# A change to a kernel

A Trainium2 kernel in raw Bass. Each change is traced through the code before it is run; then its result is given, and at the end why.

## The inputs

From the reference program:

~~~python
D_MODEL = 2048
BATCH = 1
SEQ = 256
DEPTH = 1
N_MIXERS = 2
HEAD_DIM = 128
GDN_QK_HEADS = D_MODEL // HEAD_DIM
GDN_V_HEADS = 2 * GDN_QK_HEADS
GDN_CONV = 4
GDN_CHUNK = 64
GDN_DQK = GDN_QK_HEADS * HEAD_DIM
GDN_DV = GDN_V_HEADS * HEAD_DIM
GDN_CONV_CH = 2 * GDN_DQK + GDN_DV
GDN_IN = GDN_CONV_CH + GDN_DV + 2 * GDN_V_HEADS
NSA_Q_HEADS = D_MODEL // HEAD_DIM
NSA_KV_HEADS = NSA_Q_HEADS // 4
NSA_GROUP = NSA_Q_HEADS // NSA_KV_HEADS
N_BRANCH = 3
CMP_LEN = 32
CMP_STRIDE = 16
SLC_LEN = 64
SLC_TOP = 16
WINDOW = 512
NSA_QBLOCK = 64
NSA_DQ = NSA_Q_HEADS * HEAD_DIM
NSA_DKV = NSA_KV_HEADS * HEAD_DIM
NSA_IN = NSA_DQ + 6 * NSA_DKV + NSA_Q_HEADS * N_BRANCH
_FF_RAW = -(-8 * D_MODEL // 3)
D_FF = -(-_FF_RAW // 256) * 256
ROPE_THETA = 10000.0
POS_OFFSET_MAX = 32768
LN_EPS = 1e-5
NORM_EPS = 1e-6
ALPHA_DN = (2 * DEPTH) ** 0.25
BETA_DN = (8 * DEPTH) ** -0.25
CHUNK = 64
CONV_WIDTH = D_MODEL
CONV_K = 3
SSM_WIDTH = D_MODEL // 2
SSM_GROUP = 16
SSM_STATE = 64
def setup_inputs(seed=0):
    out = dict(first_inputs(seed))
    for name, value in second_inputs(seed + 1).items():
        if name != "x":
            out[name + "_2"] = value
    return out
def setup_inputs(seed=0):
    import zlib
    import numpy as np
    out = dict(_drawn_inputs(seed))
    spreads = {}
    factors = {'mod_b': 4.884,
     'ln_b': 3.617,
     'gdn_norm_w': 3.353,
     'norm_g_2': 5.887,
     'a_re_2': 64.0,
     'a_im_2': 64.0,
     'log_dt_2': 64.0,
     'b_re_2': 64.0,
     'b_im_2': 64.0,
     'c_re_2': 64.0,
     'c_im_2': 64.0,
     'b_glu_2': 200.0,
     'final_g_2': 22.039,
     'd_skip_2': 4.817,
     'w_glu_2': 7.005,
     'w_out_b_2': 4.262}
    for name, (base, spread) in spreads.items():
        noise = np.random.default_rng([zlib.crc32(name.encode()), seed]).standard_normal(out[name].shape)
        drawn = base * np.exp(spread * noise) if base else spread * noise
        out[name] = __import__('jax').numpy.asarray(drawn.astype(out[name].dtype))
    for name, factor in factors.items():
        out[name] = (out[name] * factor).astype(out[name].dtype)
    return out
~~~

## The kernel

This version passes the check below. Parts that the changes do not touch are left out, as marked.

~~~python
import math
from contextlib import ExitStack
import concourse.bass as bass
import concourse.mybir as mybir
F32 = mybir.dt.float32
F32R = mybir.dt.float32r
ALU = mybir.AluOpType
ACT = mybir.ActivationFunctionType
P = 128
T = 256
TT = T // P
D = 2048
KD = D // P
NH = 32
NQK = 16
NIT = NQK // 2
VH = 4
# ... lines 18 to 24 left out
LEVELS = (2, 4, 8, 16, 32)
BIG = -1.0e30
V_MODB, V_C, V_FG = 0, 96, 112
V_LNG, V_LNB, V_NG, V_CW2 = 128, 160, 192, 208
V_CW = 256
V_NW, V_BGLU, V_DSK = 512, 513, 521
# ... lines 31 to 50 stand in the diff
CK_HYB = CK_FD + 8
CK_MIX = CK_HYB + 32
# ... lines 53 to 69 left out
C_V, C_BG, C_CG, C_ZA, C_U, C_ZB, C_GA, C_GB = 0, 2048, 4096, 6144, 8192, 9216, 10240, 12288
MAGIC = 12582912.0
# ... lines 72 to 78 stand in the diff
MOD_SEQ = [c + 4 * i for c in range(4) for i in range(2)]
def build(nc, A, out):
    ctx = ExitStack()
    with ctx:
        def sb(name, shape, dt=F32):
            return ctx.enter_context(nc.sbuf_tensor(name, shape, dt))
        def sem(name):
            return ctx.enter_context(nc.semaphore(name))
        ident = sb("ident", [P, P])
        ones = sb("ones", [P, P])
        mneg = sb("mneg", [P, P])
# ... lines 90 to 92 left out
        identc = masks[:, 5, 0:64]
        pick2 = masks[0:2 * NH, 5, 64:64 + NH]
        vc = sb("vc", [P, 640])
        modt = sb("modt", [P, 96])
# ... lines 97 to 108 left out
        at = [0]
# ... lines 110 to 119 left out
        oT = take(NH, T)
# ... lines 121 to 123 left out
        acc = take(2, 512)
        mod_at = [at[0] + 2048 * i for i in range(3)]
        pend = take(8, T)
        zpend = take(VH, T)
        qk = take(4, T)
        vT = take(VH, T)
        zt = take(8, P)
        Xb = take(8, P)
        tb_at = at[0]
        Tb = take(8, P)
        Xc = Xb.rearrange("p a b -> p (a b)")[:, 0:512].rearrange("p (n t) -> p n t", t=64)
        Ub = take(8, P)
        Tc, Uc = (Tb.rearrange("p a b -> p (a b)")[:, 512 * i:512 * (i + 1)].rearrange("p (n t) -> p n t", t=64)
                  for i in range(2))
        sqb = Xb.rearrange("p a b -> p (a b)")
        rnb = Tb.rearrange("p a b -> p (a b)")
        db_at = at[0]
        dTb = take(8, P)
        lTb = take(8, P)
        mod_at.append(at[0])
        aTb = take(8, P)
        vtok = take(8, P)
        kg_at = at[0]
        kg0 = take(VH, P)
        vn0 = take(VH, P)
        vn1, rhs1, ob, oz = kg0, vn0, dTb, lTb
        Sb = take(VH, P)
        rowm = take(VH, P)
        msum = take(8)
        take(VH * P - 8)
        tk = take(7, NH)
        tkc = take(7, VH)
        cwc = take(4, 8)
        ssq = take(8)
        rstd = take(8)
        sel = rstd[:, 0:1]
        bT = take(T)
        aT = take(T)
        wba = arena[:, kg_at:kg_at + 1024]
        wm = [arena[:, o:o + 2048].rearrange("p (k n) -> p k n", n=512) for o in mod_at] + mw
        gx = take(4, T)
        cstage = gx[0:KD, 0, 0:P]
        alog = take(4)
# ... lines 167 to 178 left out
        o_s = [over("oh", x_at, NH, T), over("ol", arena_at, NH, T)]
        h_s = [over("hh", h_at, KD, T), over("hl", x_at, KD, T)]
        res = arena[:, A1:B1].rearrange("p (t n) -> p t n", t=TT)
        at[0] = 0
# ... lines 183 to 191 left out
        at[0] = B2
# ... lines 193 to 212 left out
        at[0] = -(-at[0] // 8) * 8
# ... lines 214 to 222 left out
        at[0] = 0
# ... lines 224 to 229 left out
        at[0] = B1
# ... lines 231 to 253 left out
        at[0] = 0
# ... lines 255 to 257 left out
        at[0] = gb_at
# ... lines 259 to 261 left out
        def slot(n):
            return 4 * (n % 2) + n // 2
        def compact(bank):
            return bank[:].rearrange("p (a c) -> p a c", a=2)[:, :, 0:256].rearrange("p a (m t) -> p a m t", t=64)
        def four(x):
            return x.rearrange("p (a m) t -> p a m t", a=2)
        def by_n(x):
            return x.rearrange("p a m t -> p m a t")
        def heads(x):
            return x.rearrange("p (m a) t -> p m a t", a=2)
        def fl(x):
            return x.rearrange("p a b -> p (a b)")
# ... lines 274 to 276 left out
        pd = [ctx.enter_context(nc.psum_tensor(f"pd{i}", [P, 1024], F32)) for i in range(2)]
# ... lines 278 to 294 left out
        s_h1, s_h2, s_h3 = sem("s_h1"), sem("s_h2"), sem("s_h3")
        s_wb1, s_wb2 = sem("s_wb1"), sem("s_wb2")
# ... lines 297 to 302 stand in the diff
        s_pe = sem("s_pe")
        s_v = sem("s_v")
        s_a = sem("s_a")
        s_g = sem("s_g")
        s_cst = sem("s_cst")
        s_p0 = sem("s_p0")
        s_a0 = sem("s_a0")
        s_v0 = sem("s_v0")
# ... lines 311 to 329 left out
        s_oh = sem("s_oh")
        s_os = sem("s_os")
        s_osv = sem("s_osv")
# ... lines 333 to 369 left out
            def link(ins):
                n[0] += 1
                ins.then_inc(own, 1)
                eng.wait_ge(own, n[0])
# ... lines 374 to 390 left out
            def mod_load(t):
                if t >= 6:
                    sp.wait_ge(s_md, t - 5)
                k, ch = 4 * (t % 4), MOD_SEQ[t // 4]
                sp.dma_start(wm[t % 6], mod_w[:, k:k + 4, ch * 512:(ch + 1) * 512]).then_inc(s_mod[t % 6], 16)
# ... lines 396 to 493 left out
        def _(pool):
            link, restart = chain(pool, s_gg)
            def mod_load(base, t):
                pool.wait_ge(s_acc, base + (t - 1))
                k = t % 4
                pool.dma_start(mw[t % 2], mod_w[:, 4 * k:4 * k + 4, bass.ds(base * 128 + (t // 4) * 512, 512)])\
                    .then_inc(s_mw[t % 2], 16)
# ... lines 501 to 507 left out
            with nc.allow_non_contiguous_dma("gate weights"):
                pool.dma_start(wba.rearrange("p (k n) -> p k n", k=KD), w_in[:, :, GB:GB + 64]).then_inc(s_wba, 16)
                pool.dma_start(alog[0:NH, 0:1], A["gdn_a_log"].rearrange("a h -> h a")).then_inc(s_wba, 16)
                pool.dma_start(alog[0:NH, 1:2], A["gdn_dt_bias"].rearrange("a h -> h a")).then_inc(s_wba, 16)
            nc.gpsimd.memset(ones[:], 1.0).then_inc(s_cst, 1)
# ... lines 513 to 528 left out
            def batch(it, o_low=None):
                restart()
                rows = gcT[0:2 * NH, 0:P].unsqueeze(1).broadcast_to([2 * NH, VH, P])
                pick = pick2[:, bass.ds(it * VH, VH)].unsqueeze(2).broadcast_to([2 * NH, VH, P])
                nc.gpsimd.tensor_tensor(rowm[0:2 * NH], rows, pick, ALU.mult).then_inc(s_g, 1)
                if o_low:
                    o_low(1)
                for t in range(2):
                    mod_load(it * 8 + 32, t)
                for t in range(1, 22):
# ... lines 539 to 547 stand in the diff
                        low(it + 2, t)
            def o_low(i):
                pool.wait_ge(s_oh, i + 1)
                k = slice(4 * i, 4 * i + 4)
                flat4 = lambda x: x.rearrange("p a b -> p (a b)")
                nc.gpsimd.tensor_tensor(flat4(o_s[1][:, k, :]), flat4(oT[:, k, :]), flat4(o_s[0][:, k, :]).bitcast(F32),
                                        ALU.subtract).then_inc(s_os, 1)
# ... lines 555 to 557 left out
                low(0, t)
# ... lines 559 to 565 stand in the diff
            restart()
            pool.wait_ge(s_v, NIT * len(VO))
# ... lines 568 to 628 left out
        def _(pe):
            def tr(dst, src):
                n = src.shape[0]
                return nc.tensor.transpose(dst, src, ident[0:n, 0:n])
# ... lines 633 to 712 left out
            def ochunk(c):
                if c == 0:
                    pe.wait_ge(s_zo, NIT)
                if c == 12:
                    pe.wait_ge(s_cd, NIT * 2)
                pe.wait_ge(s_low, NIT * NCH + (c + 5))
                g, kp = c // 12, c % 12
                if c == 0:
                    pe.wait_ge(s_osv, 1)
                elif 2 <= c < 12:
                    pe.wait_ge(s_os, kp // 2)
                for h in range(TT):
                    for k in range(2):
                        for i, (x, w) in enumerate(((0, wh), (0, wl), (1, wh))):
                            m = nc.tensor.matmul(halves(pg[g])[:, h, :], o_s[x][:, 2 * kp + k, h * P:(h + 1) * P],
                                                 w[c % RING][:, k, :], skip_group_check=True,
                                                 start=(kp == 0 and k == 0 and i == 0), stop=False)
                m.then_inc(s_pk, 1)
# ... lines 731 to 741 left out
            for c in range(4):
                pe.wait_ge(s_h3, c + 1)
                m = gate_sums(c)
                if c == 3:
                    m.then_inc(s_p0, 1)
# ... lines 747 to 762 left out
                gchunk(0, 6 * c + 3)
                if c < 2:
# ... lines 765 to 775 stand in the diff
                gchunk(0, 6 * c + 5)
                if c < 2:
# ... lines 778 to 783 stand in the diff
                bp, bv, ba, bg = it * len(PEO), it * len(VO), it * len(AO), it * len(GO)
                def V(name): pe.wait_ge(s_v, bv + VO[name])
# ... lines 786 to 826 stand in the diff
                    return bank[64 * half:64 * half + 64, col:col + 64]
                def crossed(s, b, n):
                    return (b, slot(n)) if s == 2 else (n % 2, 4 * b + n // 2)
# ... lines 830 to 832 left out
                def flip_blocks(bank, src, at):
                    for n in range(8):
                        for b in range(2):
                            r = slice(64 * b, 64 * b + 64)
# ... lines 837 to 845 stand in the diff
                            m = nc.tensor.matmul(block(pd[par], n % 2, n // 2), lTb[0:64, n, 64:P], Tc[0:64, n, :],
                                                 start=True, stop=True)
                    else:
                        for b, n in each_block():
                            r = slice(64 * b, 64 * b + 64)
                            m = nc.tensor.matmul(block(pd[par], *crossed(s, b, n)), lTb[r, n, r], Tc[r, n, :],
# ... lines 852 to 864 stand in the diff
                        r = slice(64 * half, 64 * half + 64)
                        m = nc.tensor.matmul(block(pd[par], b, slot(n)), Uc[r, i, :], Xc[r, i, :], start=True, stop=True)
                    m.then_inc(s_pe, 1)
# ... lines 868 to 882 left out
                    t.then_inc(s_pe, 1)
# ... lines 884 to 888 left out
                par ^= 1
                for n in range(8):
                    r = slice(64 * (n % 2), 64 * (n % 2) + 64)
# ... lines 892 to 963 stand in the diff
                for n in range(4):
                    for k in range(2):
                        for i, (w, x) in enumerate(((wh, 0), (wh, 1), (wl, 0))):
# ... lines 967 to 1154 left out
        def _(act):
# ... lines 1156 to 1216 left out
            def gate_logs():
                act.wait_ge(s_p0, 7)
                a(gx[0:NH, 2, :], pd[0][0:NH, 512:512 + T], ACT.Sigmoid).then_inc(s_a0, 1)
# ... lines 1220 to 1223 left out
                a(bT[0:NH], bT[0:NH], ACT.Ln, bias=cst[0:NH, 3:4]).then_inc(s_a0, 1)
                a(alog[0:NH, 2:3], alog[0:NH, 0:1], ACT.Exp).then_inc(s_a0, 1)
            def gate_tokens():
                act.wait_ge(s_p0, 8)
                act.wait_ge(s_v0, V0["gc"])
                a(tk[:, 0:4, :].rearrange("p a b -> p (a b)"), pd[0][:, 512:512 + 4 * NH], ACT.Copy).then_inc(s_a0, 1)
                a(tk[:, 4, :], pd[0][:, 512 + NH:512 + 2 * NH], ACT.Exp).then_inc(s_a0, 1)
                a(tk[:, 6, :], pd[0][:, 512 + 4 * NH:512 + 5 * NH], ACT.Exp).then_inc(s_a0, 1)
            def tap(g, grp):
                if isinstance(g, int) and g == 0:
                    act.wait_ge(s_pk, 20 + 2 * grp + RING)
                else:
                    act.wait_ge(s_pk, g * NCH + (8 * (grp + 1) + RING))
                for n in range(4):
                    a(pend[:, grp * 4 + n, :], pg[grp][:, n * T:(n + 1) * T], ACT.Copy,
                      scale=cwc[:, 3, grp * 4 + n:grp * 4 + n + 1]).then_inc(s_cv, 1)
            def z_out(g):
# ... lines 1241 to 1254 stand in the diff
                def squares(n0):
# ... lines 1256 to 1281 stand in the diff
                        a(four(Uc).rearrange("p b m t -> p m b t"),
                          pd[par][:, 0:512].rearrange("p (m b t) -> p m b t", b=2, t=64), ACT.Copy).then_inc(s_a, 1)
                    else:
# ... lines 1285 to 1287 left out
                        a(Uc[0:64, 0:4, :], pd[par][0:64, 512:768].rearrange("p (n t) -> p n t", t=64), ACT.Copy)\
                            .then_inc(s_a, 1)
                    par ^= 1
# ... lines 1291 to 1320 stand in the diff
            gh(0, 22)
# ... lines 1322 to 1336 stand in the diff
                    if t < 22:
                        gh(j + 1, t + 2)
                    elif taps:
                        gh(j + 2, t - 22)
                    else:
                        act.wait_ge(s_pk, N_GDN + t - 21)
                        high(0, 0, t - 22)
                    if t == 8 and taps:
                        tap(j + 1, 0)
                    if t == 16 and taps:
                        tap(j + 1, 1)
                    if t in STEP_AT:
                        next(steps)
                for _ in steps:
                    pass
            def turn(j, more=None):
                z_out(j + 1)
# ... lines 1354 to 1362 stand in the diff
                a(wh[c % 4][:], wraw[c % 4], ACT.Copy).then_inc(s_hc, 1)
            def stream(j, per, c, n, events={}):
# ... lines 1365 to 1371 left out
            def o_high(i):
                k = slice(4 * i, 4 * i + 4)
                a(fl(o_s[0][:, k, :]), fl(oT[:, k, :]), ACT.Copy).then_inc(s_oh, 1)
# ... lines 1375 to 1382 left out
            act.wait_ge(s_v, (NIT - 1) * len(VO) + VO["og"])
            o_high(7)
            def ga1_out():
                act.wait_ge(s_pp, 1)
                a(ga1_row[:, 0:1024], pd[0][:], ACT.Copy, bias=1.0)
                a(ga1_row[:, 1024:D], pd[1][:], ACT.Copy, bias=1.0).then_inc(s_ap, 1)
# ... lines 1389 to 1520 left out
        def _(dve):
# ... lines 1522 to 1539 left out
            def hidden_low(c):
                dve.wait_ge(s_h2, c + 1)
                x4, h4, l4 = (b[:, 4 * c:4 * c + 4, :].rearrange("p a b -> p (a b)") for b in (xT, h_s[0], h_s[1]))
# ... lines 1543 to 1547 left out
            def mod_half(base, t, half):
                if half == 0:
                    dve.wait_ge(s_mw[t % 2], base * 8 + (16 * (t // 2 + 1) - 8 * 32))
                for k in range(2 * half, 2 * half + 2):
                    kk = (t % 4) * 4 + k
                    dst = acc[:, (t // 4) % 2, :]
                    if kk == 0:
                        m = v.tensor_scalar(dst, mw[t % 2][:, k, :], condt[:, kk:kk + 1], None, ALU.mult)
                    else:
                        m = stt(out=dst, in0=mw[t % 2][:, k, :], scalar=condt[:, kk:kk + 1], in1=dst,
                                op0=ALU.mult, op1=ALU.add)
                    if k < 3:
                        link(m)
                if half == 1:
                    m.then_inc(s_acc, 1)
                    dve.wait_ge(s_acc, base + t + 1)
# ... lines 1564 to 1576 left out
            def taps(g):
# ... lines 1578 to 1580 left out
            taps(0).then_inc(s_v0, 1)
# ... lines 1582 to 1591 left out
            for c in range(4):
# ... lines 1593 to 1606 left out
                else:
# ... lines 1608 to 1627 stand in the diff
                        dve.wait_ge(s_cv, g * 8 + 4 * grp + 4)
                    for n in range(4):
                        tile = grp * 4 + n
                        m = stt(out=pend[:, tile, sh:T], in0=pg[grp][:, n * T:(n + 1) * T - sh],
                                scalar=cwc[:, 3 - sh, tile:tile + 1], in1=pend[:, tile, sh:T],
                                op0=ALU.mult, op1=ALU.add)
                    if sh < 3:
                        link(m)
# ... lines 1636 to 1641 stand in the diff
                def Ac(name): dve.wait_ge(s_a, ba + AO0 + AO[name])
# ... lines 1643 to 1651 stand in the diff
                else:
                    dve.sem_inc(s_v, 1)
                Ac("rn")
                done(v.tensor_tensor(qk.rearrange("p a b -> p (a b)"), qk.rearrange("p a b -> p (a b)"), rnb, ALU.mult))
                PEw("rows")
# ... lines 1657 to 1663 stand in the diff
                PEw("gram")
                Ac("exp")
# ... lines 1666 to 1672 stand in the diff
                for b in range(2):
# ... lines 1674 to 1688 stand in the diff
                                         msk[s][:, 0:64].unsqueeze(1).unsqueeze(1).broadcast_to([P, 2, 4, 64]), ALU.mult))
                    par ^= 1
# ... lines 1691 to 1696 left out
                PEw("x64")
# ... lines 1698 to 1760 stand in the diff
            def stream(j, per, c, n, events={}):
# ... lines 1762 to 1765 left out
                        events[t]()
            def used(j, per, c):
                dve.wait_ge(s_ck, j * per + (c + 5))
            dve.sem_inc(s_lc, 4)
            dve.wait_ge(s_oh, 1)
# ... lines 1771 to 1777 stand in the diff
            low(0, 0, 1)
            finish(NIT - 1)
            low(0, 0, 2)
# ... lines 1781 to 1787 stand in the diff
                link(v.tensor_scalar(sc2p, modt[:, 4 * KD:5 * KD], 1.0, None, ALU.add))
# ... lines 1789 to 1818 left out
            def exp(o, x):
# ... lines 1820 to 2107 left out
~~~

## The check

Each version is built for the chip and then run in the instruction-level simulator with its race detector on. The run must end, and the outputs must be finite and agree with the reference within bounds. A version can fail by a data race, a semaphore race, a deadlock, NaN or inf, wrong values, a read of memory that it has not written, or a refusal by the build. The simulator fills memory that was never written with NaN and refuses most reads of bytes that still belong to an earlier tile. The race detector takes semaphore waits and drains, with what follows from them, as order. Queue order serves between TensorE's matmuls and transposes, except in the row-tile case below; on another engine it does not order a compute instruction's write after an earlier compute instruction's read, whatever the distance. It also counts as data races, when nothing orders them, two engines on one PSUM bank and 32-partition quadrant, reads included; two matmuls from different row tiles of one tiling mode into one bank and quadrant; and two Pool instructions in which different Q7 cores both read or both write the same 16 partitions, the cores being counted from each operand's start partition. A wait on an engine's compute instruction covers its earlier compute instructions. Most reads of SBUF or PSUM bytes last written under another tensor's name are refused, padding included.

## Change 1, to the kernel above

~~~diff
--- before.py
+++ after.py
@@ -31,20 +31,19 @@
 V_ROWS = (128, 128, 128, 128, 17)
 def order(*names):
     return {n: i + 1 for i, n in enumerate(names)}
-PEO = order("ssq", "rows", "vtok", "gram", "ktok", "t2", "x2", "tx2", "u2", "x4", "tx4", "u4", "x8",
-            "tx8", "u8", "x16", "tx16", "u16", "x32", "tx32", "u32", "x64", "ux64", "v0", "s", "o0", "r",
-            "qs", "v1", "o1", "mod", "otr")
-VO = order("scal", "qkn", "dt", "lt", "u2", "at", *[f"{a}{s}" for s in LEVELS for a in ("x", "t")],
-           "x64", "u64", "o0", "rhs1", "o1", "oz", "on", "og", "modt")
-AO = order("rn", "exp", "vtok", "kg", "t2", *[f"u{s}" for s in LEVELS], "v0", "s", "qs", "v1",
-           "rstd", "qkv", "z")
+PEO = order("ssq", "rows", "gram", "ktok", "t2", "x2", "tx2", "u2", "x4", "tx4", "u4", "x8",
+            "tx8", "u8", "x16", "tx16", "u16", "x32", "tx32", "u32", "x64", "ux64", "v0", "md0", "s", "o0", "r",
+            "qs", "v1", "o1", "md1")
+VO = order("scal", "qkn", "dt", "lt", "lm", "at", "tc", "uc", *[f"{a}{s}" for s in LEVELS for a in ("x", "t")],
+           "x64", "u64", "md0", "o0", "rhs1", "o1", "oz", "md1", "on", "og")
+AO = order("rn", "exp", "kg", "vtok", "z", *[f"u{s}" for s in LEVELS], "v0", "s", "qs", "v1", "qkv", "rstd")
 GO = order("rowm")
 LN_QSCALE = -0.5 * math.log(128.0)
 N_VEC = 12
 NCH = 24
 N_GDN = NCH * (NIT + 1)
 RING = 3
-PAUSE = (1, 4)
+PAUSE = (3, 4, 23)
 CK_FF = 40
 CK_FB = CK_FF + 16
 CK_FD = CK_FB + 24 * (KF // 4 - 1)
@@ -72,7 +71,7 @@
 LN2_HI = 0.693359375
 LN2_LO = math.log(2.0) - LN2_HI
 TURN = (6.28125, 0.0019350051879882812, 2 * math.pi - 6.28125 - 0.0019350051879882812)
-AO0 = 2
+AO0 = 1
 N_CST = 1 + 4 + 1 + 1 + 6
 A0 = {"cond": 1, "vec": 3, "x0": 4, "x3": 7, "beta": 8, "sp": 10, "tok": 13}
 V0 = {"cw": 1, "gc": 2, "tok": 3}
@@ -297,6 +296,7 @@
         s_cd = sem("s_cd")
         s_qk = sem("s_qk")
         s_sq1 = sem("s_sq1")
+        s_ot = sem("s_ot")
         s_zo = sem("s_zo")
         s_cv = sem("s_cv")
         s_acc = sem("s_acc")
@@ -539,9 +539,7 @@
                     if o_low and t < 6:
                         o_low(t + 1)
                     low(it + 1, t + 2)
-                    if t == 4:
-                        mod_load(it * 8 + 32, 2)
-                    if t >= 8 and t % 2 == 0 and t <= 16:
+                    if t >= 6 and t % 2 == 0 and t <= 16:
                         mod_load(it * 8 + 32, t // 2 - 1)
                 if not o_low:
                     for t in range(RING):
@@ -559,7 +557,7 @@
             for t in range(RING):
                 low(1, t)
             pool.wait_ge(s_md, 32)
-            pool.wait_ge(s_v0, V0["tok"])
+            pool.wait_ge(s_v0, V0["gc"])
             with pool.Fori(0, NIT - 1) as j:
                 batch(j)
             batch(NIT - 1, o_low)
@@ -765,11 +763,6 @@
                     mod_part(8 * c + 14)
                 elif c == 2:
                     mod_cols(7)
-                else:
-                    pe.wait_ge(s_v0, V0["gc"])
-                    for t, (row, w) in enumerate(((3, 0), (3, 1), (2, 0), (2, 1), (0, 0))):
-                        m = tr(pd[0][:, 512 + t * NH:512 + (t + 1) * NH], gx[0:NH, row, w * P:(w + 1) * P])
-                    m.then_inc(s_p0, 1)
                 gchunk(0, 6 * c + 4)
                 if c < 2:
                     mod_part(8 * c + 15)
@@ -778,6 +771,10 @@
                     mod_cols(2 * c + 3)
                     for t in range(8 * c + 16, 8 * c + 19):
                         mod_part(t)
+            pe.wait_ge(s_v0, V0["gc"])
+            for t, (row, w) in enumerate(((3, 0), (3, 1), (2, 0), (2, 1), (0, 0))):
+                m = tr(pd[0][:, 512 + t * NH:512 + (t + 1) * NH], gx[0:NH, row, w * P:(w + 1) * P])
+            m.then_inc(s_p0, 1)
             def pdv(i):
                 return pd[i][:].rearrange("p (c h t) -> p c h t", c=TT, h=VH)
             def delta(it):
@@ -786,41 +783,41 @@
                 def Ac(name): pe.wait_ge(s_a, ba + AO0 + AO[name])
                 pe.wait_ge(s_sq1, it + 1)
                 if it:
-                    pe.wait_ge(s_v, bv - len(VO) + VO["og"])
+                    pe.wait_ge(s_v, bv - len(VO) + VO["md1"])
+                else:
+                    pe.wait_ge(s_a0, A0["tok"])
                 for n in range(2):
                     m = nc.tensor.matmul(pd[0][:, n * 512:(n + 1) * 512], ones[:], sqb[:, n * 512:(n + 1) * 512],
                                          start=True, stop=True)
                 m.then_inc(s_pe, 1)
-                pe.wait_ge(s_v, bv)
+                yield
+                Ac("rn")
                 pe.wait_ge(s_g, bg + GO["rowm"])
                 for n in range(2):
                     r = slice(NH * n, NH * (n + 1))
-                    m = nc.tensor.matmul(pd[1][:, n * 512:(n + 1) * 512], ones[r, :],
+                    m = nc.tensor.matmul(pd[0][:, n * 512:(n + 1) * 512], ones[r, :],
                                          rowm[r].rearrange("p a b -> p (a b)"), start=True, stop=True)
                 m.then_inc(s_pe, 1)
                 yield
-                Ac("rn")
-                for c in range(TT):
-                    for h in range(VH):
-                        m = tr(pdv(0)[:, c, h], vT[:, h, c * P:(c + 1) * P])
-                m.then_inc(s_pe, 1)
-                yield
                 V("qkn")
-                Ac("vtok")
+                if it:
+                    pe.wait_ge(s_v, bv)
                 for w in range(2):
                     for c in range(TT):
                         for h in range(2):
-                            m = nc.tensor.matmul(pd[0][:, w * 512 + (c * 2 + h) * P:w * 512 + (c * 2 + h + 1) * P],
+                            m = nc.tensor.matmul(pd[1][:, w * 512 + (c * 2 + h) * P:w * 512 + (c * 2 + h + 1) * P],
                                                  qk[:, 2 + h, c * P:(c + 1) * P],
                                                  qk[:, (2 if w == 0 else 0) + h, c * P:(c + 1) * P],
                                                  start=True, stop=True)
                 m.then_inc(s_pe, 1)
                 V("dt")
                 for h in range(2):
-                    m = tr(pd[1][:, h * P:(h + 1) * P], qk[:, 2 + h, 0:P])
+                    tr(pd[0][:, h * P:(h + 1) * P], qk[:, 2 + h, 0:P])
+                for h in range(VH):
+                    m = tr(pd[0][:, 512 + h * P:512 + (h + 1) * P], vT[:, h, 0:P])
                 m.then_inc(s_pe, 1)
                 yield
-                V("u2")
+                V("lm")
                 Ac("kg")
                 def block(bank, half, i):
                     col = 512 * (i // 4) + 64 * (i % 4)
@@ -837,9 +834,13 @@
                             m = nc.tensor.matmul(block(bank, b, slot(n)), src[r, at(n), :], ident[r, r],
                                                  start=True, stop=True)
                     return m
-                flip_blocks(pd[1], Uc, slot).then_inc(s_pe, 1)
-                yield
-                par = 0
+                flip_blocks(pd[0], Uc, slot)
+                for h in range(VH):
+                    col = 512 * (h // 2) + 256 + P * (h % 2)
+                    m = tr(pd[0][:, col:col + P], vT[:, h, P:T])
+                m.then_inc(s_pe, 1)
+                yield
+                par = 1
                 def x_step(s):
                     if s == 64:
                         for n in range(8):
@@ -852,13 +853,16 @@
                                                  start=True, stop=True)
                     m.then_inc(s_pe, 1)
                 V("at")
-                Ac("t2")
+                V("tc")
                 x_step(2)
                 yield
                 for s in LEVELS:
                     V(f"x{s}")
                     if s > 2:
                         Ac(f"u{s // 2}")
+                    else:
+                        V("uc")
+                        Ac("vtok")
                     par ^= 1
                     for b, n in each_block():
                         half, i = crossed(s, b, n)
@@ -892,72 +896,74 @@
                     u = Ub[r, n, 64:P] if n % 2 else Uc[r, n // 2, :]
                     m = nc.tensor.matmul(block(pd[par], 0, slot(n)), Xc[r, n // 2, :], u, start=True, stop=True)
                 m.then_inc(s_pe, 1)
-                assert par == 0
+                assert par == 1
                 yield
                 V("u64")
+                def mod_flip(i):
+                    pe.wait_ge(s_acc, it * 8 + 36 + 4 * i)
+                    for q in range(4):
+                        m = tr(pd[0][:, 512 + q * P:512 + (q + 1) * P], acc[:, i, q * P:(q + 1) * P])
+                    m.then_inc(s_pe, 1)
                 for h in range(VH):
-                    m = nc.tensor.matmul(pd[1][:, h * P:(h + 1) * P], Ub[:, h, :], vtok[:, h, :], start=True, stop=True)
+                    m = nc.tensor.matmul(pd[0][:, h * P:(h + 1) * P], Ub[:, h, :], vtok[:, h, :], start=True, stop=True)
                 m.then_inc(s_pe, 1)
+                mod_flip(0)
                 yield
                 Ac("v0")
                 for h in range(VH):
-                    m = nc.tensor.matmul(pd[0][:, h * P:(h + 1) * P], kg0[:, h, :], vn0[:, h, :], start=True, stop=True)
+                    m = nc.tensor.matmul(pd[1][:, h * P:(h + 1) * P], kg0[:, h, :], vn0[:, h, :], start=True, stop=True)
                 m.then_inc(s_pe, 1)
                 for h in range(VH):
-                    m = nc.tensor.matmul(pd[0][:, 512 + h * P:512 + (h + 1) * P], aTb[:, h, :], vn0[:, h, :],
+                    m = nc.tensor.matmul(pd[1][:, 512 + h * P:512 + (h + 1) * P], aTb[:, h, :], vn0[:, h, :],
                                          start=True, stop=True)
                 m.then_inc(s_pe, 1)
                 yield
                 Ac("s")
                 for h in range(VH):
-                    m = nc.tensor.matmul(pd[1][:, h * P:(h + 1) * P], qk[:, 2 + h // 2, P:T], Sb[:, h, :],
+                    m = nc.tensor.matmul(pd[0][:, h * P:(h + 1) * P], qk[:, 2 + h // 2, P:T], Sb[:, h, :],
                                          start=True, stop=True)
                 m.then_inc(s_pe, 1)
+                V("md0")
                 for h in range(VH):
-                    m = nc.tensor.matmul(pd[1][:, 512 + h * P:512 + (h + 1) * P], qk[:, h // 2, P:T], Sb[:, h, :],
+                    m = nc.tensor.matmul(pd[0][:, 512 + h * P:512 + (h + 1) * P], qk[:, h // 2, P:T], Sb[:, h, :],
                                          start=True, stop=True)
                 m.then_inc(s_pe, 1)
                 yield
                 V("rhs1")
                 for h in range(VH):
-                    m = nc.tensor.matmul(pd[0][:, h * P:(h + 1) * P], Ub[:, VH + h, :], rhs1[:, h, :],
+                    m = nc.tensor.matmul(pd[1][:, h * P:(h + 1) * P], Ub[:, VH + h, :], rhs1[:, h, :],
                                          start=True, stop=True)
                 m.then_inc(s_pe, 1)
                 yield
                 Ac("v1")
                 Ac("qs")
                 for h in range(VH):
-                    m = nc.tensor.matmul(pd[1][:, h * P:(h + 1) * P], aTb[:, VH + h, :], vn1[:, h, :],
+                    m = nc.tensor.matmul(pd[0][:, h * P:(h + 1) * P], aTb[:, VH + h, :], vn1[:, h, :],
                                          start=True, stop=True)
                 m.then_inc(s_pe, 1)
-                yield
-                V("o1")
-                pe.wait_ge(s_acc, it * 8 + 40)
-                for q in range(8):
-                    m = tr(pd[1][:, q * P:(q + 1) * P], acc[:, q // 4, (q % 4) * P:(q % 4 + 1) * P])
-                m.then_inc(s_pe, 1)
+                mod_flip(1)
                 yield
                 V("on")
                 for c in range(TT):
                     for h in range(VH):
-                        m = tr(pdv(0)[:, c, h], oz[:, c * VH + h, :])
-                m.then_inc(s_pe, 1)
-                yield
-            def beside(steps, project):
+                        m = tr(pdv(1)[:, c, h], oz[:, c * VH + h, :])
+                m.then_inc(s_ot, 1)
+                yield
+            def beside(steps, before, project):
+                project(0)
                 next(steps)
+                if before:
+                    next(before)
                 for c in range(1, NCH):
                     project(c)
                     if c not in PAUSE:
                         next(steps)
-                for _ in steps:
-                    pass
-            gchunk(1, 0)
-            for j in range(NIT - 2):
-                beside(delta(j), lambda c: gchunk(j + 1, c))
-                gchunk(j + 2, 0)
-            beside(delta(NIT - 2), lambda c: gchunk(NIT - 1, c))
-            ochunk(0)
-            beside(delta(NIT - 1), ochunk)
+                return steps
+            steps = None
+            for j in range(NIT - 1):
+                steps = beside(delta(j), steps, lambda c: gchunk(j + 1, c))
+            steps = beside(delta(NIT - 1), steps, ochunk)
+            next(steps)
             def chunk(j, per, c, bank, act, k0, first, last):
                 pe.wait_ge(s_lc, j * per + (c + 5))
                 s = c % 4
@@ -1241,14 +1247,16 @@
                 act.wait_ge(s_pk, g * NCH + (NCH + RING))
                 a(zpend.rearrange("p a b -> p (a b)"), (pd[1] if isinstance(g, int) and g == 0 else pg[0])[:], ACT.Copy)\
                     .then_inc(s_zo, 1)
-            def silus(g):
+            def silu_qk(g):
+                act.wait_ge(s_cd, g * 2 + 1)
+                a(qk.rearrange("p a b -> p (a b)"), pend[:, 0:4, :].rearrange("p a b -> p (a b)"), ACT.Silu).then_inc(s_qk, 1)
+            def silu_v(g):
                 act.wait_ge(s_cd, g * 2 + 2)
-                a(qk.rearrange("p a b -> p (a b)"), pend[:, 0:4, :].rearrange("p a b -> p (a b)"), ACT.Silu).then_inc(s_qk, 1)
                 a(vT.rearrange("p a b -> p (a b)"), pend[:, 4:8, :].rearrange("p a b -> p (a b)"), ACT.Silu).then_inc(s_a, 1)
             def silu_z(g):
                 act.wait_ge(s_zo, g + 1)
                 a(zt.rearrange("p a b -> p (a b)"), zpend.rearrange("p a b -> p (a b)"), ACT.Silu).then_inc(s_a, 1)
-            def delta(it):
+            def delta(it, more):
                 bp, bv = it * len(PEO), it * len(VO)
                 def PEw(name): act.wait_ge(s_pe, bp + PEO[name])
                 def V(name): act.wait_ge(s_v, bv + VO[name])
@@ -1256,26 +1264,26 @@
                     for n in range(n0, n0 + VH):
                         link(a(Xb[:, n, :], ob[:, n, :], ACT.Square, accum_out=ssq[:, n:n + 1]))
                 restart()
-                nc.scalar.preload_act_table_set("natural_log_exp_and_others")
                 PEw("ssq")
                 link(a(rnb, pd[0][:], ACT.Ln, bias=cst[:, 0:1]))
                 link(a(rnb[:, 0:512], rnb[:, 0:512], ACT.Exp, scale=-0.5, bias=cst[:, 2:3]))
                 a(rnb[:, 512:1024], rnb[:, 512:1024], ACT.Exp, scale=-0.5).then_inc(s_a, 1)
+                yield
                 V("dt")
                 a(dTb.rearrange("p a b -> p (a b)"), dTb.rearrange("p a b -> p (a b)"), ACT.Exp).then_inc(s_a, 1)
                 yield
-                PEw("vtok")
-                a(vtok.rearrange("p a b -> p (a b)"), pd[0][:], ACT.Copy).then_inc(s_a, 1)
-                yield
                 PEw("ktok")
                 for h in range(VH):
-                    m = a(kg0[:, h, :], pd[1][:, (h // 2) * P:(h // 2 + 1) * P], ACT.Copy, scale=tkc[:, 6, h:h + 1])
-                m.then_inc(s_a, 1)
+                    a(kg0[:, h, :], pd[0][:, (h // 2) * P:(h // 2 + 1) * P], ACT.Copy, scale=tkc[:, 6, h:h + 1])
+                a(vtok[:, 0:VH, :].rearrange("p a b -> p (a b)"), pd[0][:, 512:1024], ACT.Copy).then_inc(s_a, 1)
                 yield
                 PEw("t2")
-                a(heads(Tc), by_n(compact(pd[1])), ACT.Copy).then_inc(s_a, 1)
-                yield
-                par = 0
+                a(vtok[:, VH:8, :].rearrange("p (a b) t -> p a (b t)", a=2),
+                  pd[0][:].rearrange("p (a c) -> p a c", a=2)[:, :, 256:512], ACT.Copy).then_inc(s_a, 1)
+                yield
+                silu_z(it)
+                yield
+                par = 1
                 for s in LEVELS:
                     PEw(f"u{s}")
                     if s < 32:
@@ -1291,30 +1299,37 @@
                     yield
                 PEw("v0")
                 for h in range(VH):
-                    m = a(vn0[:, h, :], pd[1][:, h * P:(h + 1) * P], ACT.Copy, scale=tkc[:, 2, h:h + 1])
+                    m = a(vn0[:, h, :], pd[0][:, h * P:(h + 1) * P], ACT.Copy, scale=tkc[:, 2, h:h + 1])
                 m.then_inc(s_a, 1)
                 yield
                 PEw("s")
-                a(Sb.rearrange("p a b -> p (a b)"), pd[0][:, 0:512], ACT.Copy).then_inc(s_a, 1)
+                a(Sb.rearrange("p a b -> p (a b)"), pd[1][:, 0:512], ACT.Copy).then_inc(s_a, 1)
                 yield
                 PEw("qs")
                 for h in range(VH):
-                    m = a(ob[:, VH + h, :], pd[1][:, 512 + h * P:512 + (h + 1) * P], ACT.Copy, scale=tkc[:, 4, h:h + 1])
+                    m = a(ob[:, VH + h, :], pd[0][:, 512 + h * P:512 + (h + 1) * P], ACT.Copy, scale=tkc[:, 4, h:h + 1])
                 m.then_inc(s_a, 1)
                 V("o0")
                 squares(0)
                 yield
                 PEw("v1")
                 for h in range(VH):
-                    m = a(vn1[:, h, :], pd[0][:, h * P:(h + 1) * P], ACT.Copy, scale=tkc[:, 3, h:h + 1])
+                    m = a(vn1[:, h, :], pd[1][:, h * P:(h + 1) * P], ACT.Copy, scale=tkc[:, 3, h:h + 1])
                 m.then_inc(s_a, 1)
+                if more:
+                    silu_qk(it + 1)
+                    silu_v(it + 1)
+                else:
+                    act.wait_ge(s_a, it * len(AO) + AO0 + AO["v1"])
+                    act.sem_inc(s_a, 1)
+                nc.scalar.preload_act_table_set("natural_log_exp_and_others")
                 yield
                 V("o1")
                 squares(VH)
                 link(a(rstd, ssq, ACT.Ln, scale=1.0 / P, bias=cst[:, 0:1]))
                 a(rstd, rstd, ACT.Exp, scale=-0.5).then_inc(s_a, 1)
                 yield
-            STEP_AT = (1, 3, 4, 6, 9, 11, 13, 15, 17, 19, 20, 21, 22, 23)
+            STEP_AT = (1, 2, 3, 6, 7, 9, 11, 13, 15, 17, 19, 20, 21, 22, 23)
             act.wait_ge(s_v0, V0["cw"])
             gate_logs()
             gh(0, 21)
@@ -1322,15 +1337,16 @@
             tap(0, 0)
             gh(0, 23)
             tap(0, 1)
-            gate_tokens()
+            silu_qk(0)
             gh(1, 0)
             gh(1, 1)
             z_out(0)
             gh(1, 2)
-            silus(0)
-            silu_z(0)
+            silu_v(0)
+            nc.scalar.preload_act_table_set("natural_log_exp_and_others")
+            gate_tokens()
             def beside(j, taps=True):
-                steps = delta(j)
+                steps = delta(j, taps)
                 for t in range(1, 24):
                     if t < 6 and not taps:
                         o_high(t + 1)
@@ -1354,9 +1370,6 @@
                 if more:
                     more()
                 gh(j + 2, 2)
-                silus(j + 1)
-                act.wait_ge(s_v, j * len(VO) + VO["oz"])
-                silu_z(j + 1)
             def high(j, per, c):
                 act.wait_ge(s_w[c % 4], j * (4 * per) + (W_GDN + 16 * (c // 4 + 1)))
                 act.wait_ge(s_ck, j * per + (c + 1))
@@ -1608,20 +1621,6 @@
                     for n in range(18, 21):
                         first_low(n)
             dve.wait_ge(s_cst, N_CST)
-            dve.wait_ge(s_a0, A0["sp"])
-            v.memset(Ub[64:P, :, 0:64], 0.0)
-            gxv = lambda r: gx[0:NH, r, :]
-            link(stt(out=gxv(1), in0=aT[0:NH], scalar=0.0, in1=bT[0:NH], op0=ALU.max, op1=ALU.add))
-            link(v.tensor_scalar(gxv(1), gxv(1), alog[0:NH, 2:3], -1.0, ALU.mult, ALU.mult))
-            link(v.memset(gxv(0), 1.0))
-            for c in range(TT):
-                link(v.tensor_tensor_scan(gx[0:NH, 3, c * P:(c + 1) * P], gx[0:NH, 0, c * P:(c + 1) * P],
-                                          gx[0:NH, 1, c * P:(c + 1) * P], 0.0, ALU.mult, ALU.add))
-            v.tensor_copy(gx[NH:2 * NH, 3, 0:P], gx[0:NH, 3, P:T])
-            v.tensor_scalar(gx[0:NH, 0, 0:P], gx[0:NH, 3, 0:P], -1.0, gx[0:NH, 3, P - 1:P], ALU.mult, ALU.add)\
-                .then_inc(s_v0, 1)
-            dve.wait_ge(s_a0, A0["tok"])
-            v.tensor_scalar(tk[:, 5, :], tk[:, 4, :], -1.0, None, ALU.mult).then_inc(s_v0, 1)
             def conv(g, grp):
                 for sh in range(1, 4):
                     if sh == 1:
@@ -1636,6 +1635,29 @@
                     else:
                         m.then_inc(s_cd, 1)
                     yield
+            def squares(it):
+                dve.wait_ge(s_qk, it + 1)
+                fq = qk.rearrange("p a b -> p (a b)")
+                v.tensor_tensor(sqb, fq, fq, ALU.mult).then_inc(s_sq1, 1)
+            for _ in conv(0, 0):
+                pass
+            dve.wait_ge(s_a0, A0["sp"])
+            v.memset(Ub[64:P, :, 0:64], 0.0)
+            gxv = lambda r: gx[0:NH, r, :]
+            link(stt(out=gxv(1), in0=aT[0:NH], scalar=0.0, in1=bT[0:NH], op0=ALU.max, op1=ALU.add))
+            link(v.tensor_scalar(gxv(1), gxv(1), alog[0:NH, 2:3], -1.0, ALU.mult, ALU.mult))
+            link(v.memset(gxv(0), 1.0))
+            for c in range(TT):
+                link(v.tensor_tensor_scan(gx[0:NH, 3, c * P:(c + 1) * P], gx[0:NH, 0, c * P:(c + 1) * P],
+                                          gx[0:NH, 1, c * P:(c + 1) * P], 0.0, ALU.mult, ALU.add))
+            v.tensor_copy(gx[NH:2 * NH, 3, 0:P], gx[0:NH, 3, P:T])
+            v.tensor_scalar(gx[0:NH, 0, 0:P], gx[0:NH, 3, 0:P], -1.0, gx[0:NH, 3, P - 1:P], ALU.mult, ALU.add)\
+                .then_inc(s_v0, 1)
+            squares(0)
+            for _ in conv(0, 1):
+                pass
+            dve.wait_ge(s_a0, A0["tok"])
+            v.tensor_scalar(tk[:, 5, :], tk[:, 4, :], -1.0, None, ALU.mult).then_inc(s_v0, 1)
             def delta(it, mods):
                 bp, ba, bv = it * len(PEO), it * len(AO), it * len(VO)
                 def PEw(name): dve.wait_ge(s_pe, bp + PEO[name])
@@ -1643,9 +1665,6 @@
                 def done(m): m.then_inc(s_v, 1)
                 restart()
                 dve.wait_ge(s_v0, V0["tok"])
-                dve.wait_ge(s_qk, it + 1)
-                fq = qk.rearrange("p a b -> p (a b)")
-                v.tensor_tensor(sqb, fq, fq, ALU.mult).then_inc(s_sq1, 1)
                 link(v.tensor_copy(tkc, tk[:, :, bass.ds(it * VH, VH)]))
                 if mods:
                     done(taps(it + 1))
@@ -1657,7 +1676,7 @@
                 for c in range(TT):
                     for h in range(VH):
                         n = c * VH + h
-                        m = stt(out=dTb[:, n, :], in0=pd[1][:, n * P:(n + 1) * P], scalar=tkc[:, c, h:h + 1], in1=mneg[:],
+                        m = stt(out=dTb[:, n, :], in0=pd[0][:, n * P:(n + 1) * P], scalar=tkc[:, c, h:h + 1], in1=mneg[:],
                                 op0=ALU.subtract, op1=ALU.min)
                 done(m)
                 yield
@@ -1666,7 +1685,7 @@
                 for c in range(TT):
                     for h in range(VH):
                         n, b = c * VH + h, c * 2 + h // 2
-                        m = stt(out=lTb[:, n, :], in0=pd[0][:, b * P:(b + 1) * P], scalar=tkc[:, 2 + c, h:h + 1],
+                        m = stt(out=lTb[:, n, :], in0=pd[1][:, b * P:(b + 1) * P], scalar=tkc[:, 2 + c, h:h + 1],
                                 in1=dTb[:, n, :], op0=ALU.mult, op1=ALU.mult)
                 done(m)
                 dve.wait_ge(s_v, bv + VO["lt"])
@@ -1674,15 +1693,20 @@
                     r = slice(64 * b, 64 * b + 64)
                     m = v.tensor_tensor(by_n(four(Uc[r])), heads(lTb[r, :, r]),
                                         m1t[r, 0:64].unsqueeze(1).unsqueeze(1).broadcast_to([64, 4, 2, 64]), ALU.mult)
-                link(m)
-                done(v.tensor_tensor(Uc, identc.unsqueeze(1).broadcast_to([P, 8, 64]), Uc, ALU.subtract))
+                done(m)
                 for b in range(4):
                     m = v.tensor_tensor(aTb[:, 2 * b:2 * b + 2, :],
-                                        pd[0][:, 512 + b * P:512 + (b + 1) * P].unsqueeze(1).broadcast_to([P, 2, P]),
+                                        pd[1][:, 512 + b * P:512 + (b + 1) * P].unsqueeze(1).broadcast_to([P, 2, P]),
                                         dTb[:, 2 * b:2 * b + 2, :], ALU.mult)
                 done(m)
                 yield
-                par = 0
+                PEw("t2")
+                done(v.tensor_tensor(heads(Tc), identc.unsqueeze(1).unsqueeze(1).broadcast_to([P, 4, 2, 64]),
+                                     by_n(compact(pd[0])), ALU.subtract))
+                dve.wait_ge(s_v, bv + VO["lm"])
+                done(v.tensor_tensor(Uc, identc.unsqueeze(1).broadcast_to([P, 8, 64]), Uc, ALU.subtract))
+                yield
+                par = 1
                 for s in LEVELS:
                     PEw(f"x{s}")
                     done(v.tensor_tensor(four(Xc), compact(pd[par]),
@@ -1698,63 +1722,62 @@
                 done(v.tensor_copy(Xc[:, 0:4, :].rearrange("p a b -> p (a b)"), pd[par][:, 0:256]))
                 yield
                 PEw("ux64")
-                done(v.tensor_scalar(heads(Ub[0:64, :, 64:P]), by_n(compact(pd[0])[0:64]), -1.0, None, ALU.mult))
-                yield
+                done(v.tensor_scalar(heads(Ub[0:64, :, 64:P]), by_n(compact(pd[1])[0:64]), -1.0, None, ALU.mult))
+                yield
+                PEw("md0")
+                mod_sum(it, 0)
                 PEw("o0")
-                done(v.tensor_copy(ob[:, 0:VH, :].rearrange("p a b -> p (a b)"), pd[0][:, 512:1024]))
+                done(v.tensor_copy(ob[:, 0:VH, :].rearrange("p a b -> p (a b)"), pd[1][:, 512:1024]))
                 yield
                 PEw("r")
                 for h in range(VH):
-                    m = stt(out=rhs1[:, h, :], in0=pd[1][:, h * P:(h + 1) * P], scalar=tkc[:, 5, h:h + 1],
+                    m = stt(out=rhs1[:, h, :], in0=pd[0][:, h * P:(h + 1) * P], scalar=tkc[:, 5, h:h + 1],
                             in1=vtok[:, VH + h, :], op0=ALU.mult, op1=ALU.add)
                 done(m)
                 yield
                 PEw("o1")
+                Ac("qs")
                 done(v.tensor_tensor(ob[:, VH:8, :].rearrange("p a b -> p (a b)"),
-                                     ob[:, VH:8, :].rearrange("p a b -> p (a b)"), pd[1][:, 0:512], ALU.add))
+                                     ob[:, VH:8, :].rearrange("p a b -> p (a b)"), pd[0][:, 0:512], ALU.add))
                 dve.wait_ge(s_v, bv + VO["o1"])
-                dve.wait_ge(s_a, ba + AO0)
+                Ac("z")
                 done(v.tensor_tensor(oz, ob, zt, ALU.mult))
+                PEw("md1")
+                mod_sum(it, 1)
+                if mods:
+                    squares(it + 1)
                 dve.wait_ge(s_v, bv + VO["oz"])
                 Ac("rstd")
                 done(v.tensor_tensor(oz, oz, rstd.unsqueeze(2).broadcast_to([P, 8, P]), ALU.mult))
                 yield
-            def columns(it):
-                def PEw(name): dve.wait_ge(s_pe, it * len(PEO) + PEO[name])
-                PEw("mod")
-                link(v.tensor_reduce(msum, pd[1][:].rearrange("p (q t) -> p q t", t=P), mybir.AxisListType.X, ALU.add))
-                v.tensor_tensor(modt[:, bass.ds(it * 8 + 32, 8)], msum,
-                                vc[:, bass.ds(it * 8 + V_MODB + 32, 8)], ALU.add).then_inc(s_v, 1)
+            def mod_sum(it, i):
+                link(v.tensor_reduce(msum[:, 4 * i:4 * i + 4], pd[0][:, 512:1024].rearrange("p (q t) -> p q t", t=P),
+                                     mybir.AxisListType.X, ALU.add))
+                col = it * 8 + 32 + 4 * i
+                v.tensor_tensor(modt[:, bass.ds(col, 4)], msum[:, 4 * i:4 * i + 4], vc[:, bass.ds(col + V_MODB, 4)],
+                                ALU.add).then_inc(s_v, 1)
             def finish(it):
-                def PEw(name): dve.wait_ge(s_pe, it * len(PEO) + PEO[name])
-                PEw("otr")
-                m = v.tensor_scalar(oT[:, bass.ds(it * VH, VH), :].rearrange("p h (c t) -> p c h t", c=TT),
-                                    pd[0][:].rearrange("p (c h t) -> p c h t", c=TT, h=VH), vc[:, V_NW:V_NW + 1], None,
-                                    ALU.mult)
-                m.then_inc(s_v, 1)
-            for grp in range(2):
-                for _ in conv(0, grp):
-                    pass
+                dve.wait_ge(s_ot, it + 1)
+                v.tensor_scalar(oT[:, bass.ds(it * VH, VH), :].rearrange("p h (c t) -> p c h t", c=TT),
+                                pd[1][:].rearrange("p (c h t) -> p c h t", c=TT, h=VH), vc[:, V_NW:V_NW + 1], None,
+                                ALU.mult).then_inc(s_v, 1)
             def mods(base, t):
-                if t == 0:
-                    mod_half(base, 0, 0)
-                if t < 15:
-                    mod_half(base, (t + 1) // 2, (t + 1) % 2)
+                if t < 16:
+                    mod_half(base, t // 2, t % 2)
             with dve.Fori(0, NIT - 1) as j:
                 steps = delta(j, True)
-                for t in range(17):
+                for t in range(18):
                     next(steps, None)
-                    if t == 4:
+                    if t == 5:
                         first = conv(j + 1, 0)
-                    if 4 <= t < 7:
+                    if 5 <= t < 8:
                         next(first)
-                    if t == 12:
+                    if t == 13:
                         second = conv(j + 1, 1)
-                    if 12 <= t < 15:
+                    if 13 <= t < 16:
                         next(second)
                     mods(j * 8 + 32, t)
                 finish(j)
-                columns(j)
             def low(j, per, c):
                 dve.wait_ge(s_hc, j * per + (c + 1))
                 v.tensor_tensor(wl[c % 4][:], wraw[c % 4], wh[c % 4][:].bitcast(F32), ALU.subtract).then_inc(s_lc, 1)
@@ -1771,7 +1794,7 @@
             v.tensor_tensor(fl(o_s[1][:, 0:4, :]), fl(oT[:, 0:4, :]), fl(o_s[0][:, 0:4, :]).bitcast(F32),
                             ALU.subtract).then_inc(s_osv, 1)
             steps = delta(NIT - 1, False)
-            for t in range(17):
+            for t in range(18):
                 next(steps, None)
                 mods(NIT * 8 + 24, t)
             low(0, 0, 0)
@@ -1781,7 +1804,6 @@
             dve.wait_ge(s_oh, 8)
             v.tensor_tensor(fl(o_s[1][:, 28:32, :]), fl(oT[:, 28:32, :]), fl(o_s[0][:, 28:32, :]).bitcast(F32),
                             ALU.subtract).then_inc(s_osv, 1)
-            columns(NIT - 1)
             def factors():
                 restart()
                 lng, lnb = vc[:, V_LNG:V_LNG + KD], vc[:, V_LNB:V_LNB + KD]
~~~

### Trace

**Step 1, hunks.**
- Tables: `PEO`, `VO` and `AO` are reordered; `otr`, `mod` and `vtok` leave `PEO`; `PAUSE` goes from (1, 4) to (3, 4, 23); `AO0` goes from 2 to 1.
- `s_ot` is added.
- Pool: the mod_load 2 moves from t=4 to t=6; the wait before the batches becomes `V0["gc"]`.
- PE prologue: the gate transposes into pd[0] move after the loop.
- PE delta: the pd[0] and pd[1] roles swap; rows go to pd[0] and gram to pd[1]; v transposes join ktok and t2; `mod_flip(0/1)` goes into pd[0][512:1024]; the output transpose signals `s_ot`; `beside` now runs the previous generator's tail.
- ACT: `silus` splits into `silu_qk` and `silu_v`, both moved inside delta after v1; `silu_z` moves into delta; `turn` loses its silus.
- DVE: the gate block moves after conv(0,0); `squares(it)` (qk squared into `sqb`) moves into the end of the previous delta; `mod_sum` replaces `columns`; 18 steps replace 17.

**Step 2, semaphore counts.** PE increments per delta in code order are ssq, rows, gram, ktok, t2, the x/tx/u run, x64, ux64, v0, md0, s, o0, r, qs, v1, o1, md1: 31, in `PEO` order. DVE: scal, qkn, dt, lt, lm, at, tc, uc, ten for the levels, x64, u64, md0, o0, rhs1, o1, oz, md1, on, and og from `finish`: 28, as in `VO`. ACT: rn, exp, kg, vtok, z, five u, v0, s, qs, v1, qkv, rstd: 16, as in `AO`. The one `silu_v(0)` before them gives `AO0` = 1. In the last pass, `act.sem_inc(s_a, 1)` stands in for qkv. The counts agree.

**Step 3, generator lengths.** The level yields are partly left out. Old DVE had 7 yields besides them and 17 trips, so 10 fits; new DVE has 8 + 10 = 18, matching `range(18)`. ACT has 15 yields, and `STEP_AT` has 15 entries. PE before its tail has 5 + 10 + 6 = 21 yields; `beside` calls next once, then for c in 1..23 without 3, 4 and 23 that is 20, in all 21. The tail with `V("on")` is then run by `next(before)`. They agree.

**Step 4, can the late tail deadlock?** PE for j+1 issues project(0) and ssq before otr(j). ssq waits `s_sq1 >= j+2` and md1 of j. DVE raises both within delta(j), before `on`. `squares(j+1)` needs `s_qk >= j+2`, which ACT raises after v1 of j, having waited for `s_cd`. The convs of j+1 sit at DVE steps 5 to 7 and 13 to 15, ahead of step 17. Then `on` needs rstd, which needs only o1, and `finish` gets `s_ot`. No cycle shows in the printed lines.

**Step 5, PSUM banks in the second half.** v0 writes pd[0] low and md0 pd[0] high, which are separate banks. s and o0 write pd[1] after `Ac("v0")`; the u64 read of pd[1] is already covered by `V("u64")`. r writes pd[0] low after `Ac("s")`, which covers the v0 read. qs writes pd[0] high after `V("md0")`. v1 writes pd[1] low after the s copy. o1 writes pd[0] low after `V("rhs1")`, and mod_flip(1) writes pd[0] high after `Ac("qs")`. otr takes pd[1] after `on`; the next gram waits `pe.wait_ge(s_v, bv)`, covering `finish`. Closed.

**Step 6, first half.** ssq is in pd[0], read by ACT; rows rewrite it after `Ac("rn")`. ktok rewrites pd[0] after `V("dt")`, and t2 after `Ac("kg")`, which now also covers the vtok half read of pd[0] high. x2 enters pd[1] after `V("at")`, the last gram read. tx2 enters pd[0] after `V("uc")` and `Ac("vtok")`. All ordered.

**Step 7, mod accumulators and pool.** mod_flip(0) waits `it*8+36`, the fourth tile of base it*8+32, done at DVE step 7; mod_flip(1) waits +40, done at step 15. Both md waits precede the reuse of `acc` in the next pass. The pool's load 7 at t=16 waits base+6, which follows DVE's wait for rows, so the next `rowm` write comes after PE has read it.

**Step 8, moved `squares` and its destination.** `squares(it + 1)` writes `sqb`, and `sqb = Xb.rearrange("p a b -> p (a b)")`: all 1024 columns of Xb. Who else uses Xb at that time? On ACT, `def squares(n0)` runs `a(Xb[:, n, :], ob[:, n, :], ACT.Square, accum_out=ssq[:, n:n + 1])`. `squares(0)` fills Xb[:, 0:4] after o0; it precedes v1 and `silu_qk(it+1)` on ACT, so DVE's wait on `s_qk` covers it.
`squares(VH)` fills Xb[:, 4:8], columns 512 to 1023 of `sqb`. On ACT it comes after `V("o1")`, later than `silu_qk(it + 1)`, whose `s_qk` increment is all that DVE waits for.

**Step 9, is any other order present?** For it=0, DVE raises o1 (s_v 24), waits for its own o1, then `Ac("z")` (AO 5, far earlier than rstd), does oz, waits `PEw("md1")`, does mod_sum(0,1), waits `s_qk >= 2`, and writes `sqb`. PE's md1 follows `Ac("v1")`, `Ac("qs")` and `s_acc`; nothing in it follows ACT's `squares(VH)`. `Ac("rstd")`, which would cover that write, stands after the `sqb` write. In the other direction ACT waits only for `V("o1")`, raised before DVE's `squares`, and `link` only concerns ACT's own semaphore. So ACT's write of Xb[:, 4:8] and DVE's write of the same bytes have no order either way. The Trainium skill's architecture overview says engines run in parallel and synchronize only through semaphores. The old code put squares at the start of the next delta, after `on` had waited for rstd.
PE's ssq(1) also reads `sqb` after `s_sq1` alone, so it races with ACT's write as well, and could sum values of ob squared.

**Step 10, remaining places.** `silu_qk(it+1)` rewrites qk after `PEw("v1")`, later than PE's r and qs reads. `silu_v` overwrites vT after the flips read it. zt is rewritten in delta it+1 after exp, later than oz. The initial `squares(0)` has no ACT squares beside it. Some prologue lines are left out and cannot be judged.

**Step 11, weighing.** Counts, yields and banks hold together, so the pass should begin without a deadlock. The first certain fault is the unordered pair on Xb/sqb in the first loop pass, present on every schedule as a missing order; wrong norms would only be its possible consequence. The forecast is a data race report.

Verdict before the run: it fails with a data race (chance of passing: 5 in 100).

### Result

The version failed with a data race.

~~~text
PsumBankConflict: PSUM bank conflict (core 0): Activation READ(pd0) and the earlier DVE READ(pd0) both use PSUM bank 4, partitions 0-31, and nothing orders them: the earlier instruction is DVE instruction #131 and engine Activation is only synchronized with DVE instructions through #124.
Prior Instruction I-20174 : DVE TensorTensor wait:S[s_pe]>=R[DVE_tmp_20171] out=[dt.float32@arena_set+20480:[[31900, 128], [1, 512]]] in=[dt.float32@masks_set+640:[[768, 128], [0, 4], [0, 2], [1, 64]], dt.float32@pd0_set:[[1024, 128], [64, 4], [512, 2], [1, 64]]] op=AluOpType.subtract  update:S[s_v]++1
Current Instruction I-18061 : ACT Activation wait:S[s_pe]>=R[Activation_tmp_18058] out=[dt.float32@arena_set+26112:[[31900, 128], [1, 512]]] in=[dt.float32@pd0_set+256:[[1024, 128], [512, 2], [1, 256]], 0, 1, 0] func=ActivationFunctionType.Copy  update:S[s_a]++1
~~~

## Trying a fix

DVE I-20174 (#131), the `tc` subtract, and ACT I-18061, the second `vtok` copy, both read pd0: columns 0-255 and 512-767 against 256-511 and 768-1023, hence the same banks. Both wait only for PE's t2; ACT's DVE coverage stops at #124. The change packed v transposes beside the flips and gave `tc` to DVE. One order is needed; ACT waiting for `tc` delays no `x2`.
Two more missing orders appear. Step 8's Xb pair is real: `squares(it + 1)` must follow `Ac("rstd")`. Also, `ochunk(0)` waits for `s_osv`, which DVE raises only after `finish(NIT - 2)`; that waits for `s_ot` from a PE tail queued behind `ochunk(0)`: a deadlock. That tail must precede the last `beside`.

~~~diff
--- before.py
+++ after.py
@@ -963,5 +963,6 @@
             for j in range(NIT - 1):
                 steps = beside(delta(j), steps, lambda c: gchunk(j + 1, c))
-            steps = beside(delta(NIT - 1), steps, ochunk)
+            next(steps)
+            steps = beside(delta(NIT - 1), None, ochunk)
             next(steps)
             def chunk(j, per, c, bank, act, k0, first, last):
@@ -1279,4 +1280,5 @@
                 yield
                 PEw("t2")
+                V("tc")
                 a(vtok[:, VH:8, :].rearrange("p (a b) t -> p a (b t)", a=2),
                   pd[0][:].rearrange("p (a c) -> p a c", a=2)[:, :, 256:512], ACT.Copy).then_inc(s_a, 1)
@@ -1745,8 +1747,8 @@
                 PEw("md1")
                 mod_sum(it, 1)
+                dve.wait_ge(s_v, bv + VO["oz"])
+                Ac("rstd")
                 if mods:
                     squares(it + 1)
-                dve.wait_ge(s_v, bv + VO["oz"])
-                Ac("rstd")
                 done(v.tensor_tensor(oz, oz, rstd.unsqueeze(2).broadcast_to([P, 8, P]), ALU.mult))
                 yield
~~~

`V("tc")` orders the bank reads, and `tc` itself needs only PE's t2, so no cycle arises. `rstd` follows ACT's squares and needs no next-pass ssq. The final tail now reaches `s_ot` 7 before `ochunk(0)` waits for `s_osv`. All increments keep their counts and order. Left-out waits in the prologue and the last pass remain the main risk of another hidden fault. Chance of passing: 66 in 100.

The patched version passed the check.

The run confirms the three hunks together, in the simulator and not on a chip; no run tested any hunk alone. `V("tc")` cures the reported fault and gives up the overlap of the two reads; the other hunks give up some overlap too. DVE waiting for `Ac("vtok")` before `tc` would also order them. Two phrases are too strong: "must follow" and "must precede", since other orders could serve. Of the "two more missing orders" only the Xb pair is one; the other is a cycle of waits. The "final tail" that reaches `s_ot` 7 is that of `delta(NIT - 2)`; the tail of `delta(NIT - 1)` comes later and raises it to 8.

## Why change 1 failed

Two engines may not use one PSUM bank and 32-partition quadrant unordered, reads included, even at disjoint columns: the check and the Trainium skill's PSUM page say so. Before the change the t2 result had one reader, `a(heads(Tc), by_n(compact(pd[1])), ACT.Copy)`, and vtok its own earlier step. A chip would be harmed when the reads overlap: the page measured ScalarE-read with VectorE-read as `PSUM_COLLISION`, with mostly wrong data.

The trace in hindsight. Right outcome, wrong cause. The trace took steps 8 and 9, the Xb/sqb pair, as decisive; the message names pd0.
- Step 6, "All ordered": false. It followed writers against readers and did not set DVE's `tc` read against ACT's vtok read.
- Step 11, "The first certain fault is the unordered pair on Xb/sqb": false; pd0 is met first. Its "Counts, yields and banks hold together" is false as to banks.
- Step 4, "No cycle shows": false. It did not follow `ochunk(0)` to its `s_osv` wait; the printed lines give a deadlock, which no run reached.
- Step 9, "after `s_sq1` alone": false; ssq(1) also waits for md1 of the pass before. That wait does not cover ACT's `squares(VH)`, but PE's wait for `s_zo` in `gchunk(2, 0)`, ahead of ssq(1), does: `z_out(1)` comes after `squares(VH)` on ACT. So PE's read does not race with ACT's write, and the conclusion that it does is false too.

The Xb pair in steps 8 and 9 follows from the printed code, but no run reported it; the patched version orders it. Step 3's level yields rested on left-out lines.

To carry over. When a change packs two results into one PSUM bank and 32-partition quadrant, list every access there by engine and require an order between accesses from different engines, reads included, even for disjoint columns.
